# Transformer block: gated linear attention, forgetting attention, gated MLP, output gate

A Trainium2 kernel in Tile, and a series of changes to it. Each change is traced through the code, then its result is given.

The kernel runs one block over 256 tokens, held as two halves of 128. Weights stream through `unit()`, which loads `raw` tiles up to two units ahead; the scalar engine copies them to `hi`, the vector engine subtracts to get `lo`, and the PE sums the products in the six `mm` banks. In `end1`, under `manual_schedule` for the PE, the last matmuls of the first residual are interleaved with the layer norm of each half (`stat`, `norm`, `turn`), a small projection into `pb` that `put` copies out to `ppd`, and the first three units of the MLP. `norm` works in place on `z1[t]`, `turn` transposes a 512-column group into `x1T`, `phase0` uses the first half and `phase1` the second. Data dependencies, slot counts per tag, priorities and a few `keep_in_program_order` pins fix the order.

## The inputs

The reference program's inputs, by name, type and shape:

~~~text
x: float32 [1, 256, 2048]
p: float32 [1, 1, 256, 256]
w_in: float32 [1, 2048, 13336]
w_gla_lr: float32 [1, 16, 1024]
b_gla_lr: float32 [1, 1024]
gla_norm_g: float32 [1, 512]
b_forget: float32 [1, 8]
w_branch_gla: float32 [1, 2048, 2048]
w_branch_fox: float32 [1, 1024, 2048]
w_out: float32 [1, 2048, 2048]
ln1_g: float32 [1, 2048]
ln1_b: float32 [1, 2048]
w_gate: float32 [1, 2048, 5632]
w_up: float32 [1, 2048, 5632]
conv_w: float32 [1, 3, 5632]
conv_b: float32 [1, 5632]
w_down: float32 [1, 5632, 2048]
ln2_g: float32 [1, 2048]
ln2_b: float32 [1, 2048]
w_ple_gate: float32 [1, 2048, 2048]
w_ple_proj: float32 [1, 256, 2048]
~~~

## The kernel

This version passes the check below. Parts that the changes do not touch are left out, as marked.

~~~python
from contextlib import ExitStack
import numpy as np
import concourse.bass as bass
import concourse.tile as tile
from concourse import mybir
from concourse._compat import with_exitstack
F32 = mybir.dt.float32
F32R = mybir.dt.float32r
BF16 = mybir.dt.bfloat16
U8 = mybir.dt.uint8
AF = mybir.ActivationFunctionType
ALU = mybir.AluOpType
AX = mybir.AxisListType
PSUM = bass.MemoryType.PSUM
DRAM = bass.MemoryType.DRAM
P = 128
D = 2048
S = 256
DFF = 5632
NF = DFF // P
H = 4
DK = 256
FH = 8
TAU = 16.0
ALPHA = 2 ** 0.25
LN_EPS = 1e-5
RMS_EPS = 1e-6
NEG = -1.0e30
NS = 1048
P_STAT = 5000
P_LN1 = (3000, 2000)
P_LN2 = (4000, 1000)
ZN_DVE = (0,)
AFF_DVE = (0, 2)
LN_ORDER = (1, 0, 3, 2)
GROWS = 96
PAD = 16
LPAD = 24
XSTAT = (*range(32, 64), *range(120, 136), *range(224, 284))
S8W = 2048
DN0 = 224
DNP = tuple(range(2, 20, 2))
DNW = (DNP, DNP[:-1])
WH = 1152
HSTEP = 48
OFF = dict(gq=0, gk=1024, gv=2048, gr=4096, glr=6144, fq=6160, fk=7184, fv=8208,
           ff=9232, ma=9240, mb=11288)
@with_exitstack
def tile_block(ctx: ExitStack, tc: tile.TileContext, wu, wfv, wpp, xT_in, x_in, pT_in, wlr,
               chan, gnorm, lng, ident_in, mask_in, cmask_in, out):
    nc = tc.nc
    cst = ctx.enter_context(tc.tile_pool(name="cst", bufs=1))
    wide = ctx.enter_context(tc.tile_pool(name="wide", bufs=6))
    big = ctx.enter_context(tc.tile_pool(name="big", bufs=15))
    ring = ctx.enter_context(tc.tile_pool(name="ring", bufs=4))
    sm = ctx.enter_context(tc.tile_pool(name="sm", bufs=2))
    early = ctx.enter_context(ExitStack())
    ec = early.enter_context(tc.tile_pool(name="ec", bufs=1))
    pmm = ctx.enter_context(tc.tile_pool(name="pmm", bufs=6, space=PSUM))
    pmx = ctx.enter_context(tc.tile_pool(name="pmx", bufs=2, space=PSUM))
    dr = ctx.enter_context(tc.tile_pool(name="dr", bufs=1, space=DRAM))
    chn = cst.tile([P, chan.shape[1]], F32, name="chn")
    ident = cst.tile([P, P], F32, name="ident")
    mhalf = cst.tile([P, 1], F32, name="mhalf")
    st1 = [cst.tile([P, 4, 6], F32, name=f"st1{t}") for t in range(2)]
    st20 = cst.tile([P, 4, 6], F32, name="st20")
    pad = cst.tile([P, PAD], F32, name="pad")
    def s8(shape, dt=F32, name=None):
        t = big.tile([P, S8W], dt, tag="S8", name=name)
        n = int(np.prod(shape[1:]))
        t = t[:shape[0], :n]
        if len(shape) == 3:
            return t.rearrange("p (a b) -> p a b", b=shape[2])
        if len(shape) == 4:
            return t.rearrange("p (a b c) -> p a b c", b=shape[2], c=shape[3])
        return t
    def w_tile(tag, dt, name, u):
        if tag == "lo":
            return wide.tile([P, 1024], dt, tag=tag, name=name)
        o = 0 if u in XSTAT else HSTEP
        return wide.tile([P, WH], dt, tag=tag, name=name)[:, o:o + 1024]
    def t1(name):
        return sm.tile([P, 256], F32, tag="t1", bufs=6, name=name)
    def t2(name):
        return sm.tile([P, 512], F32, tag="t2", bufs=6, name=name)
    def mmtile(name):
        return pmm.tile([P, 512], F32, tag="mm", name=name)
    def mxtile(name):
        return pmx.tile([P, 512], F32, tag="mx", name=name)
    def copy(o, i, scale=1.0):
        nc.scalar.activation(o, i, AF.Copy, bias=0.0, scale=scale)
    ctx.enter_context(tc.manual_schedule(engines={mybir.EngineType.SP}))
    nc.scalar.preload_act_table_set("natural_log_exp_and_others")
    warm = sm.tile([P, 512], BF16, tag="t1", bufs=6, name="warm")
    nc.vector.memset(warm, 0.0)
    pw_ = mmtile("warm_ps")
    for _ in range(9):
        nc.tensor.matmul(pw_, lhsT=warm[:, 0:P], rhs=warm, start=True, stop=True)
    n_prep = [0]
    ready = {}
    sums, half = {}, {}
    def prep_seven(u):
        raw = s8([P, 2048], name=f"raw{u}")
        his, los = [], []
        for h in range(2):
            e = slice(h * 1024, h * 1024 + 1024)
            nc.sync.dma_start(raw[:, e], wu[u, :, e])
            hi = w_tile("hi", F32R, f"hi{u}_{h}", u)
            lo = w_tile("lo", F32R, f"lo{u}_{h}", u)
            n = 512 * (h + 1)
            b = raw[:, h * 1024:h * 1024 + n]
            copy(hi[:, 0:n], b)
            nc.vector.tensor_tensor(lo[:, 0:n], b, hi[:, 0:n].bitcast(F32), ALU.subtract)
            his.append(hi)
            los.append(lo)
        sums[u](his[0][:, 512:1024], los[0][:, 512:1024])
        t1_, t3, t2_, t4 = [raw[:, o:o + 512] for o in range(0, 2048, 512)]
        nc.vector.tensor_tensor(t1_, t3, t1_, ALU.subtract)
        nc.vector.tensor_tensor(t3, t2_, t3, ALU.subtract)
        nc.vector.tensor_tensor(t2_, t2_, t1_, ALU.subtract)
        nc.vector.tensor_tensor(t4, t4, t2_, ALU.subtract)
        half[u] = (his, los, raw)
    def split_seven(u):
        his, los, raw = half.pop(u)
        ts = []
        for h in range(2):
            t = s8([P, 2, 1024], F32R, name=f"ts{u}_{h}")
            e = raw[:, h * 1024:h * 1024 + 1024]
            copy(t[:, 0, :], e)
            nc.vector.tensor_tensor(t[:, 1, :], e, t[:, 0, :].bitcast(F32), ALU.subtract)
            ts.append(t)
        ready[u] = (his, los, ts)
    def prep():
        u = n_prep[0]
        n_prep[0] += 1
        if u in sums:
            prep_seven(u)
            return
        his, los = [], []
        for h in range(2):
            raw = ring.tile([P, 1024], F32, tag="raw", bufs=4, name=f"raw{u}_{h}")
            nc.sync.dma_start(raw, wu[u, :, h * 1024:(h + 1) * 1024])
            hi = w_tile("hi", F32R, f"hi{u}_{h}", u)
            copy(hi, raw)
            lo = w_tile("lo", F32R, f"lo{u}_{h}", u)
            nc.vector.tensor_tensor(lo, raw, hi.bitcast(F32), ALU.subtract)
            his.append(hi)
            los.append(lo)
        ready[u] = (his, los)
    n_used = [0]
    NU = wu.shape[0]
    def unit():
        u = n_used[0]
        n_used[0] += 1
        while n_prep[0] < min(NU, u + 3):
            prep()
        for v in (u, u + 1):
            if v in half:
                split_seven(v)
        return ready.pop(u)
    xT = [s8([P, 4, 512], F32R, name=f"xT{g}") for g in range(4)]
    def load_x(g, k0, k1, step=2):
        for k in range(k0, k1, step):
            e = slice(k, k + step)
            raw = t2("xraw").rearrange("p (k t) -> p k t", t=S)[:, 0:step, :]
            nc.sync.dma_start(raw, xT_in[:, 4 * g + k:4 * g + k + step, :])
            copy(xT[g][:, e, 0:256], raw)
            nc.vector.tensor_tensor(xT[g][:, e, 256:512], raw,
                                    xT[g][:, e, 0:256].bitcast(F32), ALU.subtract)
    c_blr, c_bf = 0, 8
    c_g1, c_b1, c_g2, c_b2 = 9, 25, 41, 57
    c_cw = 73
    c_cb = c_cw + 3 * NF
    mask = ec.tile([P, 8, 256], U8, name="mask")
    cmask = ec.tile([P, 256], F32, name="cmask")
    gnb = ec.tile([P, 512], F32, name="gnb")
    reset = ec.tile([P, 256], F32, name="reset")
    ones = ec.tile([P, P], F32R, name="ones")
    gSt = ec.tile([P, 256], F32R, name="gSt")
# ... lines 180 to 183 left out
    def load_consts():
        nc.sync.dma_start(ident, ident_in)
        nc.sync.dma_start(chn, chan)
        nc.sync.dma_start(cmask, cmask_in)
    def load_consts2():
        nc.sync.dma_start(gnb, gnorm.broadcast_to([P, 512]))
        for i in range(2):
            maskf = ring.tile([P, 4, 256], F32, tag="raw", bufs=4, name=f"maskf{i}")
            nc.sync.dma_start(maskf, mask_in[:, 8 * i:8 * i + 8, :].rearrange(
                "p (l t) n -> p l (t n)", t=2))
            nc.gpsimd.tensor_copy(mask[:, 4 * i:4 * i + 4, :], maskf)
    def w_unit(ps, hi, lo, act, kts, first, last, hoff=0):
        n = len(kts)
        for i, kt in enumerate(kts):
            a = act[kt // 4]
            w0 = (hoff + i) * P
            nc.tensor.matmul(ps, lhsT=hi[i // 8 if hoff == 0 else 0][:, w0 % 1024:w0 % 1024 + P],
                             rhs=a[:, kt % 4, :], start=first and i == 0, stop=False)
            nc.tensor.matmul(ps[:, 256:512],
                             lhsT=lo[i // 8 if hoff == 0 else 0][:, w0 % 1024:w0 % 1024 + P],
                             rhs=a[:, kt % 4, 0:256], start=False, stop=last and i == n - 1)
    def w_phase(ps, hi, lo, act, t, kts, part=slice(None)):
        p4 = ps.rearrange("p (s t n) -> p s t n", s=2, t=2)
        for kt in kts[part]:
            a = act[kt // 4][:, kt % 4, :]
            w = slice(kt % 8 * P, kt % 8 * P + P)
            nc.tensor.matmul(p4[:, :, t, :], lhsT=hi[kt // 8][:, w],
                             rhs=a.rearrange("p (s t n) -> p s t n", s=2, t=2)[:, :, t, :],
                             start=t == 0 and kt == kts[0], stop=False)
            if t == 1:
                nc.tensor.matmul(ps[:, 256:512], lhsT=lo[kt // 8][:, w], rhs=a[:, 0:256],
                                 start=False, stop=kt == kts[-1])
    def comb(ps, o, scale=1.0):
        tmp = t1("tmp")
        copy(tmp, ps[:, 256:512], scale)
        a = ps[:, 0:256]
        if len(o.shape) == 3:
            a, tmp = [v.rearrange("p (t n) -> p t n", t=2) for v in (a, tmp)]
        if scale == 1.0:
            nc.vector.tensor_tensor(o, a, tmp, ALU.add)
        else:
            nc.vector.scalar_tensor_tensor(o, a, scale, tmp, ALU.mult, ALU.add)
    def x_mm(banks, w, a, toks, first, last, cs=(0, 1), part=None):
        hi, lo = w
        for t in toks:
            ah = a[:, t * P:t * P + P]
            al = a[:, 256 + t * P:256 + t * P + P]
            for i, (x, v) in enumerate(((ah, hi), (ah, lo), (al, hi))):
                for c in cs:
                    bs = banks[t][c]
                    m = 512 // len(bs)
                    for j in range(len(bs)) if part is None else (part,):
                        o = c * 512 + j * m
                        nc.tensor.matmul(bs[j][:, 0:m], lhsT=x, rhs=v[:, o:o + m],
                                         start=first and i == 0, stop=last and i == 2)
    def seven(banks, ms, w, act, kt, first, last):
        (h0, h1), (l0, l1), ts = w
        a0, a1 = [act[k // 4][:, k % 4, :] for k in (kt, kt + 1)]
# ... lines 242 to 257 left out
    def x_sums(ae, ao, o):
        d = [o[:, i * P:i * P + P] for i in range(4)]
        a11, a21, a12, a22 = ae[:, 0:P], ae[:, P:256], ao[:, 0:P], ao[:, P:256]
        for dst, a, b, op in ((d[0], a21, a22, ALU.add), (d[1], d[0], a11, ALU.subtract),
                              (d[2], a11, a21, ALU.subtract), (d[3], a12, d[1], ALU.subtract)):
            nc.vector.tensor_tensor(dst, a, b, op)
    mixers = []
    def pull(n):
        for _ in range(n):
            while mixers:
                try:
                    next(mixers[0])
                    break
                except StopIteration:
                    mixers.pop(0)
    def x_half(name, act, K, evac, pulls=0, head=0, tail=0, mid=None, done=None, end=None,
# ... lines 274 to 279 left out
        def mm(i, w, toks, cs=(0, 1), part=None):
            for j in range(2):
                kt = 2 * i + j
                x_mm(banks, (w[0][j], w[1][j]), act[kt // 4][:, kt % 4, :], toks,
                     kt == 0, kt == K - 1, cs, part)
# ... lines 285 to 304 left out
        us = [unit() for _ in range(tail)]
        def tail_mm(t, c, i):
            mm(n - tail + i, us[i], (t,), (c,))
            if i == tail - 1:
                evac(t, c, banks[t][c][0])
# ... lines 310 to 324 left out
    def log_sigmoid(z, o, m, n):
        az = t2("az")
        nc.scalar.activation(az[:m, :n], z, AF.Abs, bias=0.0, scale=1.0)
        nc.scalar.activation(az[:m, :n], az[:m, :n], AF.Exp, bias=0.0, scale=-1.0)
        nc.scalar.activation(az[:m, :n], az[:m, :n], AF.Ln, bias=1.0, scale=1.0)
        nc.vector.scalar_tensor_tensor(o, z, 0.0, az[:m, :n], ALU.min, ALU.subtract)
# ... lines 331 to 333 left out
    def fv_prep(u, hs=(0, 1), his=None, los=None):
        his, los = his or [], los or []
        for h in hs:
            raw = wide.tile([P, WH], F32, tag="hi", name=f"fvraw{u}_{h}")[:, 0:NS]
# ... lines 338 to 403 left out
    cd = dr.tile([FH, 256], F32, name="cd")
# ... lines 405 to 413 left out
    zl = sm.tile([FH, 1], F32, tag="zl", bufs=1, name="zl")
# ... lines 415 to 420 left out
    ct = sm.tile([P, 2 * FH], F32, tag="ct", bufs=1, name="ct")
    zc_ = ec.tile([FH, 256], F32, name="zc")
    nc.vector.tensor_copy(zc_, zf[:, :256])
    def fox_columns():
        pct = mxtile("pct")
        for t in range(2):
            nc.tensor.transpose(pct[:, 8 * t:8 * t + FH], zc_[:, t * P:t * P + P],
                                ident[:FH, :FH])
        copy(ct, pct[:, 0:2 * FH])
    gq, gk, gb = [s8([P, H, 512], name=n) for n in ("gq", "gk", "gb")]
    gt = sm.tile([P, H, 2, 1], F32, tag="gt", bufs=1, name="gt")
# ... lines 432 to 454 left out
    def gates_gen():
        for h in range(H):
            gla_gates(h)
            yield
        fox_columns()
    mixers.append(gates_gen())
    ofT = [s8([P, 4, 512], F32R, name=f"ofT{i}") for i in range(2)]
    def fox_gen():
        lgs, sts, ptss = {}, {}, {}
        halves = ((256, 128), (0, 256))
        def logits(h):
# ... lines 466 to 475 left out
            st = sts[h] = sm.tile([P, 8], F32, tag="fst", name="fst")
            nc.vector.tensor_reduce(st[:, 0:1], lg[:, 256:384], AX.X, ALU.max, negate=True)
            nc.vector.tensor_reduce(st[:, 1:2], lg[:, 0:256], AX.X, ALU.max, negate=True)
        def softmax(h):
            lg, st = lgs[h], sts.pop(h)
            for t, (o, n) in enumerate(halves):
                nc.scalar.activation(lg[:, o:o + n], lg[:, o:o + n], AF.Exp,
                                     bias=st[:, t:t + 1], scale=1.0,
                                     accum_out=st[:, 2 + t:3 + t])
            nc.vector.reciprocal(st[:, 4:6], st[:, 2:4])
            for t, (o, n) in enumerate(halves):
                nc.vector.tensor_scalar(lg[:, o:o + n], lg[:, o:o + n], st[:, 4 + t:5 + t],
                                        None, ALU.mult)
        def turn(h):
            lg = lgs.pop(h)
            pt = mxtile(f"pt{h}")
            for i, d in enumerate((1, 2, 0)):
                nc.tensor.transpose(pt[:, d * P:d * P + P], lg[:, i * P:i * P + P], ident)
            pts = ptss[h] = t2("pts")[:, 0:384]
            copy(pts, pt[:, 0:384])
        def values(h):
            pts = ptss.pop(h)
            po = mxtile(f"po{h}")
            nc.tensor.matmul(po[:, 0:256], lhsT=fv[:, 0, h * P:h * P + P], rhs=pts[:, 0:256],
                             start=True, stop=False)
            nc.tensor.matmul(po[:, 128:256], lhsT=fv[:, 1, h * P:h * P + P],
                             rhs=pts[:, 256:384], start=False, stop=True)
            dst = ofT[h // 4][:, h % 4, :]
            copy(dst[:, 0:256], po[:, 0:256])
            nc.vector.tensor_tensor(dst[:, 256:512], po[:, 0:256],
                                    dst[:, 0:256].bitcast(F32), ALU.subtract)
# ... lines 507 to 547 left out
    def a_gen():
        it = 0
        for h in range(H):
            q, k, b = gq[:, h, :], gk[:, h, :], gb[:, h, :]
            A = at[h] = at_all[:, h, :]
# ... lines 553 to 558 left out
            phl = sm.tile([P, 2, 2, P], F32R, tag="t2", bufs=6, name="phl")
# ... lines 560 to 568 left out
            for lev in range(1, 9):
                L = 1 << lev
# ... lines 571 to 616 left out
        def ev_v(t, c, ps, nh=nh):
            copy(vg[2 * nh + c][:, 0, t, :], ps)
        x_half(f"gv{nh}", xT, 16, ev_v, pulls=2)
    for nh in range(2):
        def ev_r(t, c, ps, nh=nh):
            th = t2("th")
            nc.scalar.activation(th, ps, AF.Tanh, bias=0.0, scale=0.5)
            nc.vector.scalar_tensor_tensor(th, th, 1.0, ps, ALU.add, ALU.mult)
            nc.vector.scalar_tensor_tensor(vg[2 * nh + c][:, 1, t, :], th, 0.5, gnb,
                                           ALU.mult, ALU.mult)
        x_half(f"gr{nh}", xT, 16, ev_r, pulls=2)
    oT = [None] * H
    def o_gen():
        parts, ogs = {}, {}
        def split(h):
            vs = s8([P, 2, 2, 512], F32R, name=f"vs{h}")
            copy(vs[:, 0], vg[h][:, 0])
            nc.vector.tensor_tensor(vs[:, 1], vg[h][:, 0], vs[:, 0].bitcast(F32), ALU.subtract)
            ah, al = [sm.tile([P, 384], F32R, tag="t2", bufs=6, name=n) for n in ("ath", "atl")]
            copy(ah, at[h])
            nc.vector.tensor_tensor(al, at[h], ah.bitcast(F32), ALU.subtract)
            parts[h] = vs, ah, al
        def product(h):
            vs, ah, al = parts.pop(h)
            for t in range(2):
# ... lines 642 to 648 left out
                st = sm.tile([P, 2], F32, tag="gst", name="gst")
# ... lines 650 to 657 left out
        def turn(h):
            oT[h] = s8([P, 4, 512], F32R, name=f"oT{h}")
            for t in range(2):
                og = ogs.pop((h, t))
                pt = mxtile(f"gt{h}_{t}")
                for i in range(4):
                    nc.tensor.transpose(pt[:, i * P:i * P + P], og[:, i * P:i * P + P], ident)
                split_T(pt, oT[h], t)
# ... lines 666 to 673 left out
    def split_T(pt, dst, t):
        p3 = pt.rearrange("p (k t) -> p k t", t=P)
        hi = dst[:, :, t * P:t * P + P]
        copy(hi, p3)
        nc.vector.tensor_tensor(dst[:, :, 256 + t * P:256 + t * P + P], p3,
                                hi.bitcast(F32), ALU.subtract)
    mixers.append(o_gen())
    sg = [s8([P, 8, 256], name=f"sg{i}") for i in range(4)]
    for n in range(32):
# ... lines 683 to 688 left out
        pull(1)
    while mixers:
        pull(1)
    early.close()
    late = ctx.enter_context(tc.tile_pool(name="late", bufs=1))
    late.tile([P, LPAD], F32, name="lpad")
    mT = [s8([P, 4, 512], F32R, name=f"mT{i}") for i in range(4)]
    fhl = None
    for n in range(16):
        hi, lo = unit()
        psa = mmtile(f"psa{n}")
        w_unit(psa, hi, lo, oT, range(16), True, True)
        if n % 2 == 0:
            fhl = unit()
        psb = mmtile(f"psb{n}")
        j = n % 2
        w_unit(psb, fhl[0][j:j + 1], fhl[1][j:j + 1], ofT, range(8), True, True)
        ya = t1("ya")
        yb = t1("yb")
# ... lines 708 to 718 left out
    x1d = dr.tile([2, P, 2048], F32, name="x1d")
    ppd = dr.tile([2, P, 1024], F32, name="ppd")
    def ln_parts(zs, stats, t, act_out, cg, cb, nm, prio):
        z = zs[t]
        mv = sm.tile([P, 8], F32, tag="mv", name="mv")
        def stat():
            with tc.high_priority(P_STAT):
                nc.vector.bn_aggr(mv[:, 0:2], stats[t])
                nc.vector.tensor_scalar(mv[:, 2:3], mv[:, 1:2], LN_EPS, None, ALU.add)
                nc.gpsimd.tensor_tensor(mv[:, 3:4], mv[:, 2:3], mhalf, ALU.pow)
                nc.vector.tensor_scalar(mv[:, 4:5], mv[:, 0:1], -1.0, mv[:, 3:4],
                                        ALU.mult, ALU.mult)
        def norm(g):
            zc = z[:, g * 512:g * 512 + 512]
            with tc.high_priority(prio):
                if g in ZN_DVE:
                    nc.vector.tensor_scalar(zc, zc, mv[:, 0:1], mv[:, 3:4], ALU.subtract,
                                            ALU.mult)
                else:
                    nc.scalar.activation(zc, zc, AF.Identity, scale=mv[:, 3:4], bias=mv[:, 4:5])
        def turn(g):
            zc = z[:, g * 512:g * 512 + 512]
            with tc.high_priority(prio):
                pt = mxtile(f"pt{nm}{t}{g}")
                for i in range(4):
                    nc.tensor.transpose(pt[:, i * P:i * P + P], zc[:, i * P:i * P + P], ident)
                y = t2("lny").rearrange("p (k t) -> p k t", t=P)
                for i in range(4):
                    kt = 4 * g + i
                    gc, bc = chn[:, cg + kt:cg + kt + 1], chn[:, cb + kt:cb + kt + 1]
                    src = pt[:, i * P:i * P + P]
                    if i % 2:
                        nc.scalar.activation(y[:, i, :], src, AF.Identity, scale=gc, bias=bc)
                    else:
                        nc.vector.tensor_scalar(y[:, i, :], src, gc, bc, ALU.mult, ALU.add)
                hi = act_out[g][:, :, t * P:t * P + P]
                copy(hi, y)
                nc.vector.tensor_tensor(act_out[g][:, :, 256 + t * P:256 + t * P + P], y,
                                        hi.bitcast(F32), ALU.subtract)
        return stat, norm, turn
    def ln_steps(zs, stats, t, act_out, gb_, cg, cb, nm):
        z = zs[t]
        mv = sm.tile([P, 8], F32, tag="mv", name="mv")
        def stat():
            with tc.high_priority(P_STAT):
                nc.vector.bn_aggr(mv[:, 0:2], stats[t])
                nc.vector.tensor_scalar(mv[:, 2:3], mv[:, 1:2], LN_EPS, None, ALU.add)
                nc.gpsimd.tensor_tensor(mv[:, 3:4], mv[:, 2:3], mhalf, ALU.pow)
                nc.vector.tensor_scalar(mv[:, 4:5], mv[:, 0:1], -1.0, mv[:, 3:4],
                                        ALU.mult, ALU.mult)
        def norm(g):
            e = slice(g * 512, g * 512 + 512)
            zc = z[:, e]
            with tc.high_priority(P_LN1[t]):
                if g in AFF_DVE:
                    nc.vector.scalar_tensor_tensor(zc, zc, mv[:, 0:1], gb_[0][:, e],
                                                   ALU.subtract, ALU.mult)
                    nc.vector.scalar_tensor_tensor(zc, zc, mv[:, 3:4], gb_[1][:, e],
                                                   ALU.mult, ALU.add)
                else:
                    nc.scalar.activation(zc, zc, AF.Identity, scale=mv[:, 3:4], bias=mv[:, 4:5])
        def turn(g):
            zc = z[:, g * 512:g * 512 + 512]
            with tc.high_priority(P_LN1[t]):
                pt = mxtile(f"pt{nm}{t}{g}")
                for i in range(4):
                    nc.tensor.transpose(pt[:, i * P:i * P + P], zc[:, i * P:i * P + P], ident)
                if g in AFF_DVE:
                    split_T(pt, act_out[g], t)
                    return
                y = t2("lny").rearrange("p (k t) -> p k t", t=P)
                for i in range(4):
                    kt = 4 * g + i
                    gc, bc = chn[:, cg + kt:cg + kt + 1], chn[:, cb + kt:cb + kt + 1]
                    src = pt[:, i * P:i * P + P]
                    if i % 2 == 0:
                        nc.scalar.activation(y[:, i, :], src, AF.Identity, scale=gc, bias=bc)
                    else:
                        nc.vector.tensor_scalar(y[:, i, :], src, gc, bc, ALU.mult, ALU.add)
                hi = act_out[g][:, :, t * P:t * P + P]
                copy(hi, y)
                nc.vector.tensor_tensor(act_out[g][:, :, 256 + t * P:256 + t * P + P], y,
                                        hi.bitcast(F32), ALU.subtract)
        return stat, norm, turn
    def residual(name, act, K, zs, stats, mid, done=None, end=None, ws=((), ())):
        for nh in range(2):
            def zp(t, c, nh=nh):
                g = 2 * nh + c
                return zs[t][:, g * 512:g * 512 + 512]
            def ev(t, c, ps, nh=nh, zp=zp):
                zc = zp(t, c)
                with tc.high_priority(P_STAT):
                    if ws[nh]:
                        nc.vector.tensor_tensor(zc, zc, ps, ALU.add)
                    else:
                        nc.vector.scalar_tensor_tensor(zc, zc, ALPHA, ps, ALU.mult, ALU.add)
                    nc.vector.bn_stats(stats[t][:, 2 * nh + c, :], zc)
            def joined(ms, zp=zp):
                p1, p5, p7, p6 = ms
                u = t2("ju")
                def onto(t, c, p):
                    with tc.high_priority(P_STAT):
                        nc.vector.scalar_tensor_tensor(zp(t, c), zp(t, c), ALPHA, p, ALU.mult,
                                                       ALU.add)
                def plus(o, a, p):
                    with tc.high_priority(P_STAT):
                        nc.vector.tensor_tensor(o, a, p, ALU.add)
                with tc.high_priority(P_STAT):
                    tc.keep_in_program_order(nc.scalar.activation(u, p1, AF.Copy, bias=0.0,
                                                                  scale=1.0))
                    tc.keep_in_program_order(nc.vector.scalar_tensor_tensor(
                        zp(0, 0), zp(0, 0), ALPHA, p1, ALU.mult, ALU.add))
                plus(u, u, p6)
# ... lines 832 to 836 left out
                plus(zp(0, 1), zp(0, 1), p5)
            x_half(f"{name}{nh}", act, K, ev, tail=2 if nh == 1 else 0, mid=mid[nh],
                   done=done if nh == 1 else None, end=end if nh == 1 else None, ws=ws[nh],
                   joined=joined)
    def affine(zs, gb_, after, gs=range(4)):
        for t in range(2):
            for g in gs:
                zc = zs[t][:, g * 512:g * 512 + 512]
                for b, op in zip(gb_, (ALU.mult, ALU.add)):
                    tc.keep_in_program_order(nc.vector.tensor_tensor(
                        zc, zc, b[:, g * 512:g * 512 + 512], op))
                    yield
            after(t)
    def load_gain(li):
        gb_ = [s8([P, 2048], name=f"lnb{li}{i}") for i in range(2)]
        for i in range(2):
            nc.sync.dma_start(gb_[i], lng[2 * li + i].broadcast_to([P, 2048]))
        return gb_
    def ple_prep(half):
        w = [s8([P, 2048], F32R, name=f"pw{half}{i}") for i in range(2)]
        pt_ = s8([P, 2, 512], F32R, name=f"pTs{half}")
        pTs = [pt_[:, k, :] for k in range(2)]
        for k in range(2):
            raw = ring.tile([P, 1024], F32, tag="raw", bufs=4, name=f"praw{half}{k}")
            nc.sync.dma_start(raw, wpp[half, :, k * 1024:k * 1024 + 1024])
            o = slice(k * 1024, k * 1024 + 1024)
            copy(w[0][:, o], raw)
            nc.vector.tensor_tensor(w[1][:, o], raw, w[0][:, o].bitcast(F32), ALU.subtract)
        pT = t2("pTr").rearrange("p (k t) -> p k t", t=S)
        nc.sync.dma_start(pT, pT_in)
        for k in range(2):
            copy(pTs[k][:, 0:256], pT[:, k, :])
            nc.vector.tensor_tensor(pTs[k][:, 256:512], pT[:, k, :],
                                    pTs[k][:, 0:256].bitcast(F32), ALU.subtract)
        return w, pTs
    z1 = [s8([P, 2048], name=f"z1{t}") for t in range(2)]
    gain = [None, None]
    def mid1(t):
        nc.sync.dma_start(z1[t], x_in[t])
    def mid1g():
        gain[0] = load_gain(0)
    x1T = [s8([P, 4, 512], F32R, name=f"x1T{g}") for g in range(4)]
    pq, first = [], []
    def end1(tail_mm):
        with tc.manual_schedule(engines={mybir.EngineType.PE}):
            pb = [[[mmtile(f"pp0{t}{c}")] for c in range(2)] for t in range(2)]
            ps, us = [], []
            def proj(k, t):
                o = slice(k * 1024, k * 1024 + 1024)
                w, pTs = pq[0]
                x_mm(pb, (w[0][:, o], w[1][:, o]), pTs[k], (t,), k == 0, k == 1)
            def put(t):
                for c in range(2):
                    o = t2("ppo")
                    copy(o, pb[t][c][0])
                    nc.gpsimd.dma_start(ppd[t, :, c * 512:c * 512 + 512], o)
            kts = [4 * g + i for g in LN_ORDER for i in range(4)]
            def phase0(i):
                us.append(unit())
                ps.append(mmtile(("psg0", "psu0", "psg1")[i]))
                w_phase(ps[i], *us[i], x1T, 0, kts)
            def phase1(j):
                for i in range(3):
                    w_phase(ps[i], *us[i], x1T, 1, kts, slice(4 * j, 4 * j + 4))
            for c in range(2):
                for i in range(2):
                    tail_mm(0, c, i)
            G = LN_ORDER
            stat0, norm0, turn0 = ln_steps(z1, st1, 0, x1T, gain[0], c_g1, c_b1, "l1")
            stat1, norm1, turn1 = ln_steps(z1, st1, 1, x1T, gain[0], c_g1, c_b1, "l1")
            stat0()
            for g in G[:2]:
                norm0(g)
            for i in range(2):
                tail_mm(1, 0, i)
            tail_mm(1, 1, 0)
            turn0(G[0])
            tail_mm(1, 1, 1)
            turn0(G[1])
            stat1()
            for g in G[2:]:
                norm0(g)
            proj(0, 0)
            turn0(G[2])
            proj(1, 0)
            put(0)
            for g in G[:2]:
                norm1(g)
            proj(0, 1)
            turn0(G[3])
            proj(1, 1)
            put(1)
            for i in range(3):
                phase0(i)
                turn1(G[i])
                if i == 0:
                    for g in G[2:]:
                        norm1(g)
            for j in range(4):
                phase1(j)
                if j == 0:
                    turn1(G[3])
            first.extend(ps)
    residual("wo", mT, 16, z1, st1, ({2: lambda: mid1(0), 3: lambda: mid1(1), 5: mid1g}, {3: lambda: pq.append(ple_prep(0))}), end=end1)
    mixers.append(affine(z1, gain[0], lambda t: nc.gpsimd.dma_start(x1d[t], z1[t]),
                         [g for g in range(4) if g not in AFF_DVE]))
    tc.keep_in_program_order(nc.scalar.preload_act_table_set("gelu_apprx_tanh_and_others"))
    gp = [t2(f"gp{i}")[:, 0:264] for i in range(2)]
    for i in range(2):
        nc.gpsimd.memset(gp[i][:, 0:2], 0.0)
    hT = [None] * 11
    hsd = dr.tile([len(DNP), P, 2, 512], F32, name="hsd")
    before = [None]
    def h_sums(i):
        j = DNP.index(i)
        def load(h, l):
            nc.gpsimd.dma_start(h.bitcast(F32), hsd[j, :, 0, :])
            nc.gpsimd.dma_start(l.bitcast(F32), hsd[j, :, 1, :])
        return load
    for nh in range(2):
        for i in DNW[nh]:
            sums[DN0 + nh * (NF // 2) + i] = h_sums(i)
    def lt(shape, dt, name):
        return late.tile(shape, dt, name=name)
    def gate_up(name):
        if first:
            return first.pop(0)
        hi, lo = unit()
        ps = mmtile(name)
        w_unit(ps, hi, lo, x1T, range(16), True, True)
        return ps
    for n in range(NF):
        if n % 4 == 0:
            hT[n // 4] = (s8 if n < 40 else lt)([P, 4, 512], F32R, name=f"hT{n // 4}")
        psg = gate_up(f"psg{n}")
        g = gp[n % 2]
# ... lines 973 to 980 left out
        for j, o in ((1, 1), (0, 0)):
            tap = g[:, o:o + 264 - 4 * o].rearrange("p (b n) -> p b n", b=2)[:, :, 0:P]
            nc.vector.scalar_tensor_tensor(y3, tap, cw[j], y3, ALU.mult, ALU.add)
        nc.scalar.activation(y, y, AF.Gelu_apprx_tanh, bias=0.0, scale=1.0)
        psu = gate_up(f"psu{n}")
        u = t1("up")
# ... lines 987 to 991 left out
        if n % 2 == 1 and n // 2 in DNP:
            sf = t2("hs")
            x_sums(before[0], y, sf)
            for i, nm in enumerate(("hsh", "hsl")):
                sp = sm.tile([P, 512], F32R, tag="t2", bufs=6, name=nm)
                if i == 0:
                    sh = sp
                    copy(sp, sf)
                else:
                    nc.vector.tensor_tensor(sp, sf, sh.bitcast(F32), ALU.subtract)
                nc.gpsimd.dma_start(hsd[DNP.index(n // 2), :, i, :], sp.bitcast(F32))
# ... lines 1003 to 1006 left out
    st2 = [st20, sm.tile([P, 4, 6], F32, tag="st2", bufs=1, name="st21")]
    def mid2(t):
        nc.sync.dma_start(z2[t], x1d[t])
    def mid2a():
        gain[1] = load_gain(1)
    def mid2b():
        pq.append(ple_prep(1))
    x2T = [s8([P, 4, 512], F32R, name=f"x2T{g}") for g in range(4)]
    pb, pq = [], []
    late_turns = []
    border = ExitStack()
    def end2(tail_mm):
        border.enter_context(tc.manual_schedule(engines={mybir.EngineType.PE}))
        stat0, norm0, turn0 = ln_parts(z2, st2, 0, x2T, c_g2, c_b2, "l2", P_LN2[0])
        stat1, norm1, turn1 = ln_parts(z2, st2, 1, x2T, c_g2, c_b2, "l2", P_LN2[1])
        late_turns.append(turn1)
        for c in range(2):
            for i in range(2):
                tail_mm(0, c, i)
        stat0()
        for g in range(4):
            norm0(g)
        for c in range(2):
            for i in range(2):
                tail_mm(1, c, i)
        stat1()
        w, pTs = pq[0]
        pb.extend([[mmtile(f"pp1{t}{c}")] for c in range(2)] for t in range(2))
        def proj(k, t):
            o = slice(k * 1024, k * 1024 + 1024)
            x_mm(pb, (w[0][:, o], w[1][:, o]), pTs[k], (t,), k == 0, k == 1)
        proj(0, 0)
        proj(0, 1)
        turn0(0)
        proj(1, 0)
        turn0(1)
        proj(1, 1)
        turn0(2)
        turn0(3)
        for g in range(4):
            norm1(g)
    def begin3(mm):
        turn1, = late_turns
        mm(0, 0)
        turn1(0)
        mm(1, 0)
        turn1(1)
        mm(0, 1)
        turn1(2)
        mm(1, 1)
        turn1(3)
        border.close()
    residual("dn", hT, NF, z2, st2, ({14: lambda: mid2(0), 15: lambda: mid2(1)}, {8: mid2a, NF // 2 - 5: mid2b}), end=end2, ws=DNW)
    pp = [s8([P, 2, 1024], name=f"ppk{i}") for i in range(2)]
    for t in range(2):
        for c in range(2):
            copy(pp[1][:, t, c * 512:c * 512 + 512], pb[t][c][0])
    mixers.append(affine(z2, gain[1], lambda t: None))
    def mid3():
        for t in range(2):
            nc.sync.dma_start(pp[0][:, t, :], ppd[t])
    for nh in range(2):
        def ev_o(t, c, ps, ab=(0, 512), nh=nh):
            th = t2("tho")
            r = t2("res")
            e = slice(*ab)
            w = slice(c * 512 + ab[0], c * 512 + ab[1])
            o = slice(nh * 1024 + w.start, nh * 1024 + w.stop)
            nc.scalar.activation(th[:, e], ps, AF.Tanh, bias=0.0, scale=0.5)
            nc.vector.scalar_tensor_tensor(th[:, e], th[:, e], 1.0, pp[nh][:, t, w],
                                           ALU.add, ALU.mult)
            nc.vector.scalar_tensor_tensor(r[:, e], th[:, e], 0.5, z2[t][:, o],
                                           ALU.mult, ALU.add)
            nc.sync.dma_start(out[t, :, o], r[:, e])
        x_half(f"pg{nh}", x2T, 16, ev_o, pulls=3, head=2 if nh == 0 else 0,
               tail=2 if nh == 1 else 0, mid={4: mid3} if nh == 0 else None,
               fine=nh == 1, begin=begin3 if nh == 0 else None)
    assert n_used[0] == NU, (n_used[0], NU)
def _wst(w):
    k, n = w.shape
    kt, nt = k // P, n // P
    per = 2048 // (kt * P)
    a = w.reshape(kt, P, nt // per, per, P).transpose(2, 1, 3, 0, 4)
    return a.reshape(nt // per, P, 2048)
def _xst(w):
    k, n = w.shape
    a = w.reshape(k // 256, 2, P, n // 1024, 1024).transpose(3, 0, 2, 1, 4)
    return a.reshape((k // 256) * (n // 1024), P, 2048)
def _swap(a, ps):
    a = a.reshape(-1, P, 4, 512)
    for n in ps:
        a[n] = a[n][:, [0, 1, 3, 2]]
    return a.reshape(-1, P, 2048)
def _fold(a):
    return np.concatenate([a[:P], a[P:][::-1]], 0)
def _chan(v):
    return v.reshape(-1, P).T
def _layout(i):
    w_in = i["w_in"][0]
    c = lambda nm, n: w_in[:, OFF[nm]:OFF[nm] + n]
    bg, bf = _wst(i["w_branch_gla"][0]), _wst(i["w_branch_fox"][0])
    br = []
    for n in range(16):
        br.append(bg[n:n + 1])
        if n % 2 == 0:
            br.append(bf[n // 2:n // 2 + 1])
    gu = np.stack([_wst(i["w_gate"][0]), _wst(i["w_up"][0])], 1).reshape(2 * NF, P, 2048)
    wu = np.concatenate(
# ... lines 1115 to 1132 left out
    for lev in range(1, 8):
        L = 1 << lev
# ... lines 1135 to 1142 left out
def kernel(**inputs):
# ... lines 1144 to 1149 left out
    for name, a in host.items():
        a = np.ascontiguousarray(a)
        arrays[f"in_{name}_dram"] = a
        args.append(nc.dram_tensor(f"in_{name}_dram", a.shape, mybir.dt.from_np(a.dtype),
                                   kind="ExternalInput").ap())
    o = nc.dram_tensor("out_0_dram", (2, P, D), F32, kind="ExternalOutput").ap()
# ... lines 1156 to 1160 left out
~~~

## The check

Each version is built for the chip and then run in the instruction-level simulator with its race detector on. The run must end, and the outputs must be finite and agree with the reference within bounds. A version can fail by a data race (a PSUM bank conflict among them), a semaphore race, a deadlock, NaN or inf, wrong values, a read of memory that it has not written, or a refusal by the build. The simulator fills memory that was never written with NaN and refuses most reads of bytes that still belong to an earlier tile. Tile gives a tile its slot at its first write; tiles of one tag take their slots in the order in which the code first writes them, while other ready work may be reordered; a deadlock over slots is found when the kernel is built.

## Change 1, to the kernel above

~~~diff
--- before.py
+++ after.py
@@ -28,7 +28,7 @@
 NEG = -1.0e30
 NS = 1048
 P_STAT = 5000
-P_LN1 = (3000, 2000)
+P_LN1 = (2000, 2000)
 P_LN2 = (4000, 1000)
 ZN_DVE = (0,)
 AFF_DVE = (0, 2)
@@ -766,17 +766,18 @@
                 nc.gpsimd.tensor_tensor(mv[:, 3:4], mv[:, 2:3], mhalf, ALU.pow)
                 nc.vector.tensor_scalar(mv[:, 4:5], mv[:, 0:1], -1.0, mv[:, 3:4],
                                         ALU.mult, ALU.mult)
-        def norm(g):
+        def norm(g, keep=lambda ins: None):
             e = slice(g * 512, g * 512 + 512)
             zc = z[:, e]
             with tc.high_priority(P_LN1[t]):
                 if g in AFF_DVE:
-                    nc.vector.scalar_tensor_tensor(zc, zc, mv[:, 0:1], gb_[0][:, e],
-                                                   ALU.subtract, ALU.mult)
+                    keep(nc.vector.scalar_tensor_tensor(zc, zc, mv[:, 0:1], gb_[0][:, e],
+                                                        ALU.subtract, ALU.mult))
                     nc.vector.scalar_tensor_tensor(zc, zc, mv[:, 3:4], gb_[1][:, e],
                                                    ALU.mult, ALU.add)
                 else:
-                    nc.scalar.activation(zc, zc, AF.Identity, scale=mv[:, 3:4], bias=mv[:, 4:5])
+                    keep(nc.scalar.activation(zc, zc, AF.Identity, scale=mv[:, 3:4],
+                                              bias=mv[:, 4:5]))
         def turn(g):
             zc = z[:, g * 512:g * 512 + 512]
             with tc.high_priority(P_LN1[t]):
@@ -919,19 +920,16 @@
             proj(0, 0)
             turn0(G[2])
             proj(1, 0)
-            put(0)
-            for g in G[:2]:
-                norm1(g)
             proj(0, 1)
             turn0(G[3])
+            for g in G:
+                norm1(g, tc.keep_in_program_order)
+            put(0)
             proj(1, 1)
             put(1)
             for i in range(3):
                 phase0(i)
                 turn1(G[i])
-                if i == 0:
-                    for g in G[2:]:
-                        norm1(g)
             for j in range(4):
                 phase1(j)
                 if j == 0:
~~~

The change equalises both `P_LN1` priorities, gathers all four `norm1` calls after `turn0(G[3])` and ahead of `put(0)`, and keeps each group's first instruction in program order. Two things are to be checked: whether the pinned `norm1` instructions wait only on work that can finish before `put` frees the `pb` banks `phase0` needs, and whether every group of `z1[1]` is normalised exactly once before its `turn1`.

`stat1()` stands ahead of all `norm1` calls, so the `mv` columns for `z1[1]` come from `tail_mm(1, 1, 1)` and earlier matmuls. A pinned `norm1` step reads these, `gain[0]` in groups 0 and 2, and its own columns of `z1[1]`, which it overwrites in place; it asks for no slot. Each `keep` wraps its instruction as it is issued, and the second vector step follows through its read of `zc`. None of this needs a bank of `phase0`, and the `hi` and `lo` tiles given to the engines before it need slots that matmuls earlier on the PE free. Tag `mm` has 6 slots for four `pb` banks and three `ps` banks, so `psg1` is the seventh and needs one freed. `put(0)` frees two, after `proj(0, 0)` and `proj(1, 0)`, into `ppo` tiles that the writes to `ppd` drain. No step waits on a later one.

`for g in G` runs groups 1, 0, 3, 2 once each, and the calls after `turn1(G[0])` are gone. All four `turn1` calls come later, and their transposes read the `zc` that these steps wrote, a tracked dependency. Equal `P_LN1` values change priority, not dependencies.

Verdict: it passes the check.

Result: the version passed the check.

## Change 2, to the kernel above

~~~diff
--- before.py
+++ after.py
@@ -28,7 +28,7 @@
 NEG = -1.0e30
 NS = 1048
 P_STAT = 5000
-P_LN1 = (3000, 2000)
+P_LN1 = (2000, 2000)
 P_LN2 = (4000, 1000)
 ZN_DVE = (0,)
 AFF_DVE = (0, 2)
@@ -766,17 +766,20 @@
                 nc.gpsimd.tensor_tensor(mv[:, 3:4], mv[:, 2:3], mhalf, ALU.pow)
                 nc.vector.tensor_scalar(mv[:, 4:5], mv[:, 0:1], -1.0, mv[:, 3:4],
                                         ALU.mult, ALU.mult)
-        def norm(g):
+        def norm(g, pin=False):
             e = slice(g * 512, g * 512 + 512)
             zc = z[:, e]
             with tc.high_priority(P_LN1[t]):
                 if g in AFF_DVE:
-                    nc.vector.scalar_tensor_tensor(zc, zc, mv[:, 0:1], gb_[0][:, e],
-                                                   ALU.subtract, ALU.mult)
+                    first = nc.vector.scalar_tensor_tensor(zc, zc, mv[:, 0:1], gb_[0][:, e],
+                                                           ALU.subtract, ALU.mult)
                     nc.vector.scalar_tensor_tensor(zc, zc, mv[:, 3:4], gb_[1][:, e],
                                                    ALU.mult, ALU.add)
                 else:
-                    nc.scalar.activation(zc, zc, AF.Identity, scale=mv[:, 3:4], bias=mv[:, 4:5])
+                    first = nc.scalar.activation(zc, zc, AF.Identity, scale=mv[:, 3:4],
+                                                 bias=mv[:, 4:5])
+                if pin:
+                    tc.keep_in_program_order(first)
         def turn(g):
             zc = z[:, g * 512:g * 512 + 512]
             with tc.high_priority(P_LN1[t]):
@@ -920,10 +923,10 @@
             turn0(G[2])
             proj(1, 0)
             put(0)
-            for g in G[:2]:
-                norm1(g)
             proj(0, 1)
             turn0(G[3])
+            for g in G[:2]:
+                norm1(g, True)
             proj(1, 1)
             put(1)
             for i in range(3):
~~~

The change equalises both `P_LN1` priorities, moves `norm1` for `G[:2]` behind `proj(0, 1)` and `turn0(G[3])`, and pins the first instruction of those two groups in program order. Two things are to be checked: whether the pinned instructions depend only on work that can complete ahead of them, and whether `norm1` for `G[2:]`, still issued after `turn1(G[0])`, precedes the `turn1` calls that read those groups.

`norm1` for group 1 is one `nc.scalar.activation`, pinned as soon as it is issued. Group 0 is in `AFF_DVE`: `first` writes `zc`, a second `nc.vector.scalar_tensor_tensor` reads and overwrites `zc`, and only then does `tc.keep_in_program_order(first)` run. The kernel's other printed pins wrap their instruction directly. Here the pin holds `first` behind the second step, and that step needs `first`. Neither can be issued.

The second place is in order: `norm1` for groups 3 and 2 stands ahead of `turn1(G[2])` and `turn1(G[3])`.

`turn1(G[1])` transposes group 0, so it never starts, and under `manual_schedule` `phase0(2)` and every `phase1` wait behind it on the PE. The three `phase0` units keep 3 × 2 = 6 `hi` tiles, all the slots, until `phase1` reads them. The `unit()` calls of `phase0(1)` and `phase0(2)` prepare two more units: their four `raw` tiles fill `ring`, their first `hi` copy finds no slot, and the next unit's `raw` load finds none either.

Verdict: it deadlocks.

Result: the version deadlocked.

~~~text
DeadlockException: Deadlock detected!
Tile hi139_0_7968 (needed by I-7969, InstActivation from kernel.py::91) is waiting for a slot of tag 'hi' of pool 'wide' (bufs=6); all of that tag's slots are held by hi136_0_7745, hi136_1_7751, hi137_0_7757, hi137_1_7763, hi138_0_7924, hi138_1_7930.
Tile raw141_0_8181 (needed by I-8182, InstDMACopy from kernel.py::142) is waiting for a slot of tag 'raw' of pool 'ring' (bufs=4); all of that tag's slots are held by raw139_0_7966, raw139_1_7972, raw140_0_8002, raw140_1_8008.
If the tiles on a line above must be live at the same time, raise bufs= for their tag or give some of them another tag.
  line 1159, in kernel: with tile.TileContext(nc) as tc:
~~~

## Change 3, on top of change 1

~~~diff
--- before.py
+++ after.py
@@ -41,6 +41,8 @@
 DN0 = 224
 DNP = tuple(range(2, 20, 2))
 DNW = (DNP, DNP[:-1])
+LATE_LO = (137, 138)
+PIN_LO = (270, 271)
 WH = 1152
 HSTEP = 48
 OFF = dict(gq=0, gk=1024, gv=2048, gr=4096, glr=6144, fq=6160, fk=7184, fv=8208,
@@ -98,7 +100,7 @@
         nc.tensor.matmul(pw_, lhsT=warm[:, 0:P], rhs=warm, start=True, stop=True)
     n_prep = [0]
     ready = {}
-    sums, half = {}, {}
+    sums, half, later = {}, {}, {}
     def prep_seven(u):
         raw = s8([P, 2048], name=f"raw{u}")
         his, los = [], []
@@ -143,16 +145,23 @@
             hi = w_tile("hi", F32R, f"hi{u}_{h}", u)
             copy(hi, raw)
             lo = w_tile("lo", F32R, f"lo{u}_{h}", u)
-            nc.vector.tensor_tensor(lo, raw, hi.bitcast(F32), ALU.subtract)
+            def rest(lo=lo, raw=raw, hi=hi):
+                return nc.vector.tensor_tensor(lo, raw, hi.bitcast(F32), ALU.subtract)
+            if u in LATE_LO:
+                later.setdefault(u, []).append(rest)
+            elif u in PIN_LO:
+                tc.keep_in_program_order(rest())
+            else:
+                rest()
             his.append(hi)
             los.append(lo)
         ready[u] = (his, los)
     n_used = [0]
     NU = wu.shape[0]
-    def unit():
+    def unit(ahead=3):
         u = n_used[0]
         n_used[0] += 1
-        while n_prep[0] < min(NU, u + 3):
+        while n_prep[0] < min(NU, u + ahead):
             prep()
         for v in (u, u + 1):
             if v in half:
@@ -889,7 +898,8 @@
             def put(t):
                 for c in range(2):
                     o = t2("ppo")
-                    copy(o, pb[t][c][0])
+                    tc.keep_in_program_order(nc.scalar.activation(
+                        o, pb[t][c][0], AF.Copy, bias=0.0, scale=1.0))
                     nc.gpsimd.dma_start(ppd[t, :, c * 512:c * 512 + 512], o)
             kts = [4 * g + i for g in LN_ORDER for i in range(4)]
             def phase0(i):
@@ -917,19 +927,32 @@
             stat1()
             for g in G[2:]:
                 norm0(g)
-            proj(0, 0)
+            proj(1, 0)
             turn0(G[2])
-            proj(1, 0)
             proj(0, 1)
             turn0(G[3])
-            for g in G:
-                norm1(g, tc.keep_in_program_order)
+            keep = tc.keep_in_program_order
+            u1, u2 = LATE_LO
+            def low(u, i):
+                with tc.high_priority(P_LN1[1]):
+                    keep(later[u][i]())
+            norm1(G[0], keep)
+            norm1(G[1], keep)
             put(0)
+            low(u1, 0)
+            norm1(G[2], keep)
             proj(1, 1)
             put(1)
-            for i in range(3):
-                phase0(i)
-                turn1(G[i])
+            phase0(0)
+            turn1(G[0])
+            low(u2, 0)
+            norm1(G[3], keep)
+            phase0(1)
+            turn1(G[1])
+            low(u1, 1)
+            phase0(2)
+            turn1(G[2])
+            low(u2, 1)
             for j in range(4):
                 phase1(j)
                 if j == 0:
@@ -1035,14 +1058,14 @@
             x_mm(pb, (w[0][:, o], w[1][:, o]), pTs[k], (t,), k == 0, k == 1)
         proj(0, 0)
         proj(0, 1)
+        for g in range(4):
+            norm1(g)
         turn0(0)
         proj(1, 0)
         turn0(1)
         proj(1, 1)
         turn0(2)
         turn0(3)
-        for g in range(4):
-            norm1(g)
     def begin3(mm):
         turn1, = late_turns
         mm(0, 0)
~~~

The change defers the `lo` subtractions of the `LATE_LO` units, pins those of `PIN_LO` and the `put` copies, and reorders `proj`, `norm1` and `phase0` calls. Two things are to be checked: whether each `pb` bank receives both `proj` terms, beginning with the one that starts it, and whether every deferred `lo` tile can get a slot, given the preps `phase0` issues, before `phase1` reads it.

`x_mm` starts a bank with `start=first and i == 0`, and `proj` passes `k == 0` as `first`. The diff replaces `proj(0, 0)` with `proj(1, 0)` and deletes the old `proj(1, 0)`. Half `t = 1` keeps `proj(0, 1)` and `proj(1, 1)`; half `t = 0` receives k = 1 alone, so `pb[0][0]` and `pb[0][1]` are first touched by a matmul with `start=False`.

Such a matmul adds to what the bank holds where an earlier matmul left the bit set, as here, so it reads bytes that nothing has written for this tile. Tag `mm` has 6 slots, long since used by earlier products, so the bytes still belong to an earlier tile and the simulator refuses the read at `pb[0][0]`. A chip is harmed too: the Trainium skill's PSUM page says that a matmul without `first_mm` accumulates where an earlier matmul left the bit set, and the k = 0 product is missing from `ppd[0]`.

In the run the reads by `phase1` come later. The deferred `lo` tiles are read only by `phase1`, and in the PE's program order `proj(1, 0)` stands ahead of every `phase0` and `phase1`.

Verdict: it reads memory that it has not written, or goes out of bounds.

Result: the version read memory that it had not written, or went out of bounds.

~~~text
RuntimeError: Attempt to read data for psum tensor pp000_7767 (id: 210) accessed memory that's potentially conflicting with
  - wo0_10_7202 (line 89, id: 204)
~~~

## Change 4, on top of change 1

~~~diff
--- before.py
+++ after.py
@@ -771,8 +771,8 @@
             zc = z[:, e]
             with tc.high_priority(P_LN1[t]):
                 if g in AFF_DVE:
-                    keep(nc.vector.scalar_tensor_tensor(zc, zc, mv[:, 0:1], gb_[0][:, e],
-                                                        ALU.subtract, ALU.mult))
+                    nc.vector.scalar_tensor_tensor(zc, zc, mv[:, 0:1], gb_[0][:, e],
+                                                   ALU.subtract, ALU.mult)
                     nc.vector.scalar_tensor_tensor(zc, zc, mv[:, 3:4], gb_[1][:, e],
                                                    ALU.mult, ALU.add)
                 else:
@@ -889,7 +889,8 @@
             def put(t):
                 for c in range(2):
                     o = t2("ppo")
-                    copy(o, pb[t][c][0])
+                    tc.keep_in_program_order(nc.scalar.activation(
+                        o, pb[t][c][0], AF.Copy, bias=0.0, scale=1.0))
                     nc.gpsimd.dma_start(ppd[t, :, c * 512:c * 512 + 512], o)
             kts = [4 * g + i for g in LN_ORDER for i in range(4)]
             def phase0(i):
~~~

The change drops the program-order pin from the vector-engine step of `norm` for `AFF_DVE` groups and pins the `put` copies on the scalar engine instead. Two things are to be checked: whether the pinned `put` copies, behind the pinned scalar `norm1` steps, wait only on `proj` results and `t2` slots that can become available, and whether both unpinned vector steps of each `AFF_DVE` group complete before `turn1` reads it.

On the scalar engine the pinned order is now `norm1` for group 1, `norm1` for group 3, two copies of `put(0)`, two copies of `put(1)`. The two `norm1` steps read `z1[1]` and `mv`, complete after `stat1()`, and take no slot. The copies of `put(0)` need `proj(0, 0)` and `proj(1, 0)`; those of `put(1)` need `proj(0, 1)` and `proj(1, 1)`. All four `proj` calls stand ahead of `phase0` on the PE, so no copy waits on `psg0`, `psu0` or `psg1`. The four `ppo` tiles take `t2` slots, of which there are 6; the `lny` tiles before them end with the `turn0` steps, and each `ppo` ends with its write to `ppd`. The activation is the same as `copy` with scale 1.0.

For groups 0 and 2 the first vector step writes `zc`, the second reads and rewrites it, and the transposes of `turn1` read the result. These are tracked dependencies on the same columns, so the pin added no order they need. Each group passes `norm1` once, in `for g in G`.

Verdict: it passes the check.

Result: the version passed the check.

## Change 5, on top of change 1

~~~diff
--- before.py
+++ after.py
@@ -766,18 +766,20 @@
                 nc.gpsimd.tensor_tensor(mv[:, 3:4], mv[:, 2:3], mhalf, ALU.pow)
                 nc.vector.tensor_scalar(mv[:, 4:5], mv[:, 0:1], -1.0, mv[:, 3:4],
                                         ALU.mult, ALU.mult)
-        def norm(g, keep=lambda ins: None):
+        def norm(g, pin=False):
             e = slice(g * 512, g * 512 + 512)
             zc = z[:, e]
             with tc.high_priority(P_LN1[t]):
                 if g in AFF_DVE:
-                    keep(nc.vector.scalar_tensor_tensor(zc, zc, mv[:, 0:1], gb_[0][:, e],
-                                                        ALU.subtract, ALU.mult))
+                    first = nc.vector.scalar_tensor_tensor(zc, zc, mv[:, 0:1], gb_[0][:, e],
+                                                           ALU.subtract, ALU.mult)
                     nc.vector.scalar_tensor_tensor(zc, zc, mv[:, 3:4], gb_[1][:, e],
                                                    ALU.mult, ALU.add)
                 else:
-                    keep(nc.scalar.activation(zc, zc, AF.Identity, scale=mv[:, 3:4],
-                                              bias=mv[:, 4:5]))
+                    first = nc.scalar.activation(zc, zc, AF.Identity, scale=mv[:, 3:4],
+                                                 bias=mv[:, 4:5])
+                if pin:
+                    tc.keep_in_program_order(first)
         def turn(g):
             zc = z[:, g * 512:g * 512 + 512]
             with tc.high_priority(P_LN1[t]):
@@ -930,6 +932,9 @@
             for i in range(3):
                 phase0(i)
                 turn1(G[i])
+                if i == 0:
+                    for g in G[2:]:
+                        norm1(g)
             for j in range(4):
                 phase1(j)
                 if j == 0:
~~~

The change replaces the `keep` callback of `norm` with a `pin` flag and adds `norm1` calls for `G[2:]` after `turn1(G[0])`. Two things are to be checked: whether each group of `z1[1]` is normalised exactly once before its `turn1` reads it, and whether the existing call `norm1(g, tc.keep_in_program_order)` still pins the intended instruction through `pin` and the local `first`.

`for g in G` already runs `norm1` on groups 1, 0, 3, 2, and the added loop runs it again on 3 and 2, in place and with the same `mv`. That second pass would spoil their values, but it shows only in a run, and the build comes first.

`norm1(g, tc.keep_in_program_order)` passes a method as `pin`, which is true, and `first` is local to `norm`, so the list `first` is untouched. For group 0 the call `tc.keep_in_program_order(first)` comes after the second `scalar_tensor_tensor` was issued. The pin holds `first` behind the second step, which the vector engine was given before the call and which reads the `zc` that `first` writes. Neither moves.

So `turn1(G[1])` never starts, and on the PE, in program order, `phase0(2)` and all of `phase1` stay behind it. The three `phase0` units hold 6 of 6 `hi` slots until `phase1` reads them. The two units prepared next fill the 4 `raw` slots and wait for `hi`; the following `raw` load waits for them.

Verdict: it deadlocks.

Result: the version deadlocked.

~~~text
DeadlockException: Deadlock detected!
Tile hi139_0_7971 (needed by I-7972, InstActivation from kernel.py::91) is waiting for a slot of tag 'hi' of pool 'wide' (bufs=6); all of that tag's slots are held by hi136_0_7745, hi136_1_7751, hi137_0_7757, hi137_1_7763, hi138_0_7927, hi138_1_7933.
Tile raw141_0_8184 (needed by I-8185, InstDMACopy from kernel.py::142) is waiting for a slot of tag 'raw' of pool 'ring' (bufs=4); all of that tag's slots are held by raw139_0_7969, raw139_1_7975, raw140_0_8005, raw140_1_8011.
If the tiles on a line above must be live at the same time, raise bufs= for their tag or give some of them another tag.
  line 1159, in kernel: with tile.TileContext(nc) as tc:
~~~
